# A change to a kernel

A Trainium2 kernel in Tile for eight cores. Each change is traced through the code before it is run; then its result is given, and at the end why.

## The inputs

From the reference program:

~~~python
D_MODEL = 1024
BATCH = 1
SEQ = 256
DEPTH = 1
DA_HEADS = 4
DA_HD = 64
DA_WIDTH = DA_HEADS * 2 * DA_HD
ML_HEADS = 4
ML_HD = 128
ML_WIDTH = ML_HEADS * ML_HD
CONV_W = 4
CHUNK = 64
Q_BLOCK = 128
N_GROUPS = 4
EXPERTS_PER_GROUP = 8
TOP_K = 2
D_EXPERT = 256
EPS = 1e-6
IN_SIZES = (DA_WIDTH, DA_WIDTH, DA_WIDTH,
            2 * ML_WIDTH, ML_WIDTH, ML_WIDTH,
            2 * ML_HEADS,
            D_MODEL, D_MODEL)
N_IN = sum(IN_SIZES)
kernel_name = 'hybrid_diffattn_mlstm_hmoe_adaln'
_drawn_inputs = setup_float32
def setup_float32(seed: int = 0) -> dict:
    key = jax.random.key(0)
    ks = jax.random.split(key, 32)
    L, D, G, E, F = DEPTH, D_MODEL, N_GROUPS, EXPERTS_PER_GROUP, D_EXPERT
    nrm = lambda k, shape, s: jax.random.normal(k, shape, jnp.float32) * s
    f_bias = jnp.broadcast_to(jnp.linspace(3.0, 6.0, ML_HEADS, dtype=jnp.float32), (L, ML_HEADS))
    b_if = jnp.concatenate([nrm(ks[5], (L, ML_HEADS), 0.1),
                            f_bias + nrm(ks[6], (L, ML_HEADS), 0.1)], axis=-1)
    return {
        'x': nrm(ks[0], (BATCH, SEQ, D), 1.0),
        'c': nrm(ks[1], (BATCH, D), 1.0),
        'w_ada': nrm(ks[2], (L, D, 6 * D), 0.5 * D ** -0.5),
        'b_ada': nrm(ks[3], (L, 6 * D), 0.01),
        'norm1': 1.0 + nrm(ks[4], (L, D), 0.02),
        'w_in': nrm(ks[7], (L, D, N_IN), D ** -0.5),
        'b_if': b_if,
        'conv_w': nrm(ks[8], (L, CONV_W, 2 * ML_WIDTH), CONV_W ** -0.5),
        'conv_b': nrm(ks[9], (L, 2 * ML_WIDTH), 0.01),
        'lam_q1': nrm(ks[10], (L, DA_HD), 0.1),
        'lam_k1': nrm(ks[11], (L, DA_HD), 0.1),
        'lam_q2': nrm(ks[12], (L, DA_HD), 0.1),
        'lam_k2': nrm(ks[13], (L, DA_HD), 0.1),
        'diff_norm': 1.0 + nrm(ks[14], (L, 2 * DA_HD), 0.02),
        'mlstm_norm': 1.0 + nrm(ks[15], (L, ML_HD), 0.02),
        'w_br_a': nrm(ks[16], (L, DA_WIDTH, D), DA_WIDTH ** -0.5),
        'w_br_m': nrm(ks[17], (L, ML_WIDTH, D), ML_WIDTH ** -0.5),
        'w_out': nrm(ks[18], (L, D, D), D ** -0.5),
        'norm2': 1.0 + nrm(ks[19], (L, D), 0.02),
        'w_rg': nrm(ks[20], (L, D, G), D ** -0.5),
        'b_rg': nrm(ks[21], (L, G), 0.01),
        'w_re': nrm(ks[22], (L, D, G * E), D ** -0.5),
        'b_re': nrm(ks[23], (L, G * E), 0.01),
        'w_e1': nrm(ks[24], (L, G, E, D, F), D ** -0.5),
        'w_e3': nrm(ks[25], (L, G, E, D, F), D ** -0.5),
        'w_e2': nrm(ks[26], (L, G, E, F, D), F ** -0.5),
        'norm_f': 1.0 + nrm(ks[27], (D,), 0.02),
    }
def setup_float32(seed=0):
    import zlib
    import numpy as np
    out = dict(_drawn_inputs(seed))
    spreads = {}
    factors = {'b_ada': 4.398,
     'norm1': 6.064,
     'conv_b': 64.0,
     'lam_q1': 8.0,
     'lam_q2': 4.417,
     'diff_norm': 8.0,
     'mlstm_norm': 8.0,
     'norm2': 4.487,
     'b_rg': 8.0,
     'b_re': 8.0,
     'norm_f': 9.676}
    for name, (base, spread) in spreads.items():
        noise = np.random.default_rng([zlib.crc32(name.encode()), seed]).standard_normal(out[name].shape)
        drawn = base * np.exp(spread * noise) if base else spread * noise
        out[name] = __import__('jax').numpy.asarray(drawn.astype(out[name].dtype))
    for name, factor in factors.items():
        out[name] = (out[name] * factor).astype(out[name].dtype)
    return out
def setup_inputs():
    return {k: jnp.asarray(v).astype(jnp.bfloat16) for k, v in setup_float32(0).items()}
~~~

## The kernel

This version passes the check below. Parts that the changes do not touch are left out, as marked.

~~~python
import numpy as np
import ml_dtypes
from concourse import mybir
import concourse.bass as bass
F32 = mybir.dt.float32
BF = mybir.dt.bfloat16
F16 = mybir.dt.float16
AF = mybir.ActivationFunctionType
ALU = mybir.AluOpType
AX = mybir.AxisListType
EPS = 1e-6
TAGS = {
    "w2": "A", "htf0": "B", "gt2b": "B", "htf1": "B1", "h2g": "B1", "x_sb": "C", "h2row": "K", "XT": "D", "wada1": "D",
    "eo": "E", "og_": "F", "w_g": "G", "ym": "G",  "fo": "I",
    "xo": "I", "hT": "K", "yr5": "C", "junk2": "L", "gth": "N", "sl": "N", "xg": "K", "w_head": "E",
"t1": "qk", "t2": "W", "o2": "cvx", "h2b": "Pm", "h2": "U", "x2": "raw", "xa": "og", "xs2": "og2",
    "ktmp": "Pt", "dq": "cv", "dk": "th", "sc": "qk", "pr": "W", "A": "Pm", "At": "Pt", "p1": "U",
}
CAP = 64
ALLC = ("core_a", "core_b", "hbm")
GROUPS = [list(range(8))]
def input_shard_spec():
    return {
        "w_ada": (None, ALLC, None),
        "c": (None, ALLC),
        "w_e1": (None, None, ALLC, None, None),
        "w_e3": (None, None, ALLC, None, None),
        "w_e2": (None, None, ALLC, None, None),
    }
def _core_tables():
    s = np.arange(128)
    tabs = np.zeros((8, 128, 640), np.float32)
    small = np.zeros((8, 128, 2), np.float32)
    ok = s[:, None] >= s[None, :]
    d = (s[:, None] - s[None, :]).astype(np.float32)
    for r in range(8):
        slope = 2.0 ** (-8.0 * ((r >> 1) + 1) / 4)
        diag = np.where(ok, -slope * d, -1e30)
        tabs[r] = np.concatenate([diag, -slope * (d + 128), diag, np.where(ok, 0.0, -1e30), ok.T], axis=1)
        small[r, :, 0] = 0.8 * (1 - (r & 1))
        small[r, :, 1] = r & 1
    return tabs.astype(ml_dtypes.bfloat16), small
def _static_tables():
    ident = np.eye(128)
    ones = np.ones((128, 128))
    t16 = np.tile(np.eye(16), (8, 1))
    tri = (np.arange(128)[:, None] < np.arange(128)[None, :]) * 1.0
    iota = np.tile((np.arange(4)[:, None] * 512 + 1 + np.arange(CAP)[None, :]).reshape(-1), (128, 1))
    iota = np.where(((iota - 1) % 512) < 12, iota, -1000)
    jbase = np.tile(np.tile(np.arange(4) * 512 + 1.0, 2), (128, 1))
    a = np.concatenate([ident, ones, t16], axis=1).astype(ml_dtypes.bfloat16)
    b = np.concatenate([tri, iota, jbase], axis=1).astype(np.float16)
    return a, b
def kernel(tc, ins, outs):
    nc = tc.nc
    out = outs[0]
    V, S, P, T, SP = nc.vector, nc.scalar, nc.gpsimd, nc.tensor, nc.sync
    ET = mybir.EngineType
    tabs_t, small_t = (nc.inline_tensor(a, name=n) for a, n in zip(_core_tables(), ("tabs_t", "small_t")))
    ca_t, cb_t = (nc.inline_tensor(a, name=n) for a, n in zip(_static_tables(), ("ca_t", "cb_t")))
    def wait_for(ins_, prev):
        tc.add_manual_dep(ins_.ins, prev.ins.name, mybir.DependencyInfo(mybir.DependencyClass.Sync, mybir.DependencyReason.DATA), reason="pace")
    with tc.sbuf_pool(name="sb", bufs=1) as sb, tc.psum_pool(name="ps", bufs=8) as psp, tc.manual_schedule(engines={ET.PE, ET.Activation, ET.SP, ET.DVE}):
        def psum(dt=F32):
            return psp.tile([128, 512 if dt == F32 else 1024], dt, name="pst", tag="ps")
        def tl(shape, dt=F32, name=None):
            return sb.tile(list(shape), dt, name=name, tag=TAGS.get(name, name))
        def warm(n, cols=256):
            ps = psum()
            for _ in range(n):
                T.matmul(ps[:, 0:cols], lhsT=wz[:, 0:128], rhs=wz[:, 0:cols], start=True, stop=True)
        oneh = tl([1, 128], F16, "oneh")
        wz = tl([128, 256], BF, "wz")
        V.memset(wz[:], 0.0)
        c_sb = tl([128, 1], BF, "c_sb")
        SP.dma_start(out=c_sb[:], in_=ins["c"].rearrange("a b -> b a"))
        wada1 = tl([128, 2048], BF, "wada1")
        SP.dma_start(out=wada1[:], in_=ins["w_ada"][0][:, 0:2048])
        S.preload_act_table_set("natural_log_exp_and_others")
        ca = tl([128, 272], BF, "ca")
        SP.dma_start(out=ca[:], in_=ca_t[:])
        x_sb = tl([128, 2, 1024], BF, "x_sb")
        x2d = ins["x"][0]
        for t in range(2):
            SP.dma_start(out=x_sb[:, t, :], in_=x2d[t * 128:(t + 1) * 128, :])
        rowp = tl([1, 556], BF, "rowp")
        off = 0
        for n, w in (("diff_norm", 128), ("mlstm_norm", 128), ("lam_q1", 64), ("lam_q2", 64), ("lam_k1", 64), ("lam_k2", 64)):
            P.dma_start(out=rowp[0:1, off:off + w], in_=ins[n][0:1, :])
            off += w
        identb, onesb, t16b = ca[:, 0:128], ca[:, 128:256], ca[:, 256:272]
        prow = tl([64, 128], BF, "prow")
        SP.dma_start(out=prow[0:48, :], in_=ins["b_ada"][0].rearrange("(j f) -> j f", f=128))
        SP.dma_start(out=prow[48:56, :], in_=ins["norm1"][0].rearrange("(j f) -> j f", f=128))
        SP.dma_start(out=prow[56:64, :], in_=ins["norm2"][0].rearrange("(j f) -> j f", f=128))
        pid = nc.partition_id()
        hh = nc.s_assert_within(pid >> 1, 0, 3, skip_runtime_bounds_check_because="partition_id() is below 8, so half of it is below 4")
        ff = pid & 1
        w_in = ins["w_in"][0].rearrange("(k p) n -> p k n", p=128)
        w_if = tl([128, 8, 8], BF, "w_if")
        w_head = tl([128, 8, 512], BF, "w_head")
        paced = []
        def load(o, i, eng=SP, depth=4):
            d = eng.dma_start(out=o, in_=i)
            if len(paced) >= depth:
                wait_for(d, paced[-depth])
            paced.append(d)
            return d
        def load_head(i, k0=0, k1=8):
            load(w_head[:, k0:k1, i * 128:(i + 1) * 128], w_in[:, k0:k1, bass.ds(ff * 1536 + hh * 128 + i * 512, 128)])
        load_head(0, 0, 4)
        SP.dma_start(out=w_if[:], in_=w_in[:, :, 3584:3592])
        epsb = tl([128, 3], F32, "epsb")
        V.memset(oneh[:], 1.0)
        V.memset(epsb[:, 0:1], EPS)
        V.memset(epsb[:, 1:2], -0.5)
        V.memset(epsb[:, 2:3], -12.0)
        def rsqrt_act(o, ss, n, tmp):
            S.activation(tmp, ss, AF.Ln, bias=epsb[0:ss.shape[0], 0:1], scale=1.0 / n)
            S.activation(o, tmp, AF.Exp, scale=-0.5)
        sc_t = tl([128, 4], F32, "sc_t")
        S.activation(sc_t[:, 0:1], c_sb[:], AF.Exp, scale=-1.0)
        V.tensor_scalar(sc_t[:, 1:2], sc_t[:, 0:1], 1.0, None, op0=ALU.add)
        V.reciprocal(sc_t[:, 2:3], sc_t[:, 1:2])
        V.tensor_tensor(sc_t[:, 3:4], c_sb[:], sc_t[:, 2:3], op=ALU.mult)
        cs2 = tl([128, 2], BF, "cs2")
        V.tensor_copy(cs2[:, 0:1], sc_t[:, 3:4])
        V.tensor_tensor(cs2[:, 1:2], sc_t[:, 3:4], cs2[:, 0:1], op=ALU.subtract)
        cf = tl([128, 272], F32, "cf")
        V.tensor_copy(cf[:], ca[:])
        identf, onesf, t16f = cf[:, 0:128], cf[:, 128:256], cf[:, 256:272]
        t32 = tl([128, 2, 32], BF, "t32")
        V.memset(t32[:], 0.0)
        for t in range(2):
            V.tensor_copy(t32[:, t, 16 * t:16 * t + 16], t16b)
        def mod_part(w, nb, name):
            ncol = 16 * nb
            ps = psum()
            for j in range(ncol):
                T.matmul(ps[:, 2 * j:2 * j + 2], lhsT=w[:, j * 128:(j + 1) * 128], rhs=cs2[:], start=True, stop=True)
            part = tl([128, ncol], F32, name + "_part")
            V.tensor_reduce(part[:], ps[:, 0:2 * ncol].rearrange("p (j a) -> p j a", a=2), axis=AX.X, op=ALU.add)
            return part
        def mod_rows(part, nb, name):
            ps2 = psum()
            row = tl([16, nb, 128], F32, name + "_row")
            for b in range(nb):
                T.transpose(ps2[0:16, b * 128:(b + 1) * 128], part[:, b * 16:(b + 1) * 16], identf)
            return row, V.tensor_copy(row[:].rearrange("p b f -> p (b f)"), ps2[0:16, 0:nb * 128])
        def mod_send(part, nb, name):
            row, cp = mod_rows(part, nb, name)
            rec = tl([128, nb, 128], F32, name + "_rec")
            with tc.collective(replica_groups=GROUPS, shared_outs=[rec[:]], sems=1, stream=name) as cc:
                inc = cc.remote_dma_broadcast_einops(rec[:].rearrange("p b f -> p (b f)"), row[:].rearrange("p b f -> p (b f)"), remote_sem=cc.sems[0], repeat="R q f -> S (R q) f")
                cc.wait_inc(cc.sems[0], inc, acquire=[rec[:]])
            return rec, cp
        def mod_sum(rec, nb):
            ps = psum()
            for b in range(nb):
                T.matmul(ps[:, b * 16:(b + 1) * 16], lhsT=rec[:, b, :], rhs=t16f, start=True, stop=True)
            return ps
        warm(13)
        rec1, e1_src = mod_send(mod_part(wada1, 1, "e1"), 1, "e1")
# ... lines 164 to 192 left out
        SP.dma_start(out=xo[:], in_=x2d.rearrange("(t s) d -> s t d", t=2)[bass.ds(pid * 16, 16), :, :])
        cb = tl([128, 128 + 4 * CAP + 8], F16, "cb")
        trib, iotab, jbase = cb[:, 0:128], cb[:, 128:128 + 4 * CAP], cb[:, 128 + 4 * CAP:]
        w_br = tl([128, 8, 1024], BF, "w_br")
        for a, n in enumerate(("w_br_a", "w_br_m")):
# ... lines 198 to 208 left out
        load(w_r[:, :, 4:36], ins["w_re"][0].rearrange("(k p) n -> p k n", p=128))
        w13 = tl([128, 4, 2, 8, 256], BF, "w13")
        def load_w13(j, depth=4):
            for a, n in enumerate(("w_e1", "w_e3")):
                src = ins[n][0, j, 0].rearrange("(k p) f -> p k f", p=128)
                for k in range(2):
                    load(w13[:, j, a, 4 * k:4 * k + 4], src[:, 4 * k:4 * k + 4, :], depth=depth)
        for j in range(3):
            load_w13(j, 4 if j < 2 else 3)
# ... lines 218 to 221 left out
        for t in range(2):
            S.activation(junk[:, 0:512], x_sb[:, t, 0:512], AF.Square, accum_out=ssp4[:, 0, t:t + 1])
            V.scalar_tensor_tensor(junk2[:, 0:512], in0=x_sb[:, t, 512:1024], scalar=1.0, in1=x_sb[:, t, 512:1024], op0=ALU.mult, op1=ALU.mult, accum_out=ssp4[:, 1, t:t + 1])
        V.tensor_tensor(ss[:], ssp4[:, 0, :], ssp4[:, 1, :], op=ALU.add)
        rs = tl([128, 4], F32, "rs")
        rsqrt_act(rs[:, 0:2], ss[:], 1024, rs[:, 2:4])
        dg = tl([128, 2, 2, 128], BF, "dg")
        for t in range(2):
            V.tensor_scalar(dg[:, t, 0, :], identb, rs[:, t:t + 1], None, op0=ALU.mult)
        for t in range(2):
            V.scalar_tensor_tensor(dg[:, t, 1, :], in0=identb, scalar=rs[:, t:t + 1], in1=dg[:, t, 0, :], op0=ALU.mult, op1=ALU.subtract)
        psP = psum(BF)
        T.transpose(psP[:, 0:64], prow[0:64, :], identb[0:64, 0:64])
        pT = tl([128, 64], F32, "pT")
        V.tensor_copy(pT[:], psP[:, 0:64])
# ... lines 237 to 239 left out
        def htf(k):
            return htfs[k // 4][:, k % 4, :]
        xps = []
        def x_t(k2):
            ps = psum()
            xps.append(ps)
            for kk in range(2):
                k = 2 * k2 + kk
                for t in range(2):
                    for a in range(2):
                        T.matmul(ps[:, kk * 256 + t * 128:kk * 256 + (t + 1) * 128], lhsT=x_sb[:, t, k * 128:(k + 1) * 128],
                                 rhs=dg[:, t, a, :], start=(a == 0), stop=(a == 1))
        warm(20)
        m1 = mod_sum(rec1, 1)
        b1 = tl([128, 8], F32, "b1")
        s1 = tl([128, 8], F32, "s1")
        V.scalar_tensor_tensor(s1[:], in0=m1[:, 8:16], scalar=1.0, in1=pT[:, 8:16], op0=ALU.add, op1=ALU.add)
        V.tensor_tensor(b1[:], m1[:, 0:8], pT[:, 0:8], op=ALU.add)
        V.tensor_tensor(s1[:], s1[:], pT[:, 48:56], op=ALU.mult)
        x_t(0)
# ... lines 260 to 270 left out
        def proj_a(k, a):
            st = dict(stop=(k == 7 and a == 1), skip_group_check=True)
            first = k == 0 and a == 0
            for t in range(2):
                T.matmul(if_ps[t], lhsT=hT[:, a, k, t * 128:(t + 1) * 128], rhs=wif2[k], start=(first and t == 0), **st)
            T.matmul(q_ps, lhsT=w_head[:, k, 0:128], rhs=hT[:, a, k, :], start=first, **st)
            T.matmul(k_ps, lhsT=w_head[:, k, 128:256], rhs=hT[:, a, k, :], start=first, **st)
        def h_lo(k):
            (P if k in (2, 5) else V).tensor_tensor(hT[:, 1, k, :], htf(k), hT[:, 0, k, :], op=ALU.subtract)
        for k in range(8):
            src = xps[k // 2][:, (k % 2) * 256:(k % 2) * 256 + 256]
            S.activation(htf(k), src, AF.Identity, bias=b1[:, k:k + 1], scale=s1[:, k:k + 1])
            V.tensor_copy(hT[:, 0, k, :], htf(k))
            if k > 0:
# ... lines 285 to 288 left out
            if k == 4:
                T.matmul(rb1[:, 0:512], lhsT=onesb[0:1, :], rhs=rowp[0:1, 0:512], start=True, stop=True)
                T.matmul(rb2, lhsT=onesb[0:1, :], rhs=rowp[0:1, 512:556], start=False, stop=True, skip_group_check=True)
        h_lo(7)
        T.transpose(psP[:, 64:74], crow[0:10, :], identb[0:10, 0:10])
        rowb = tl([128, 556], F32, "rowb")
        S.copy(rowb[:, 0:512], rb1[:, 0:512])
        V.tensor_copy(rowb[:, 512:556], rb2)
        V.tensor_copy(cT[:], psP[:, 64:74])
# ... lines 298 to 302 left out
        for a in range(2):
            P.tensor_scalar(gain[:, 1 + a, :], rowb[:, a * 128:(a + 1) * 128], smallc[:, a:a + 1], None, op0=ALU.mult)
        P.tensor_tensor(gain[:, 0, :], gain[:, 1, :], gain[:, 2, :], op=ALU.add)
        proj_a(6, 1)
        proj_a(7, 1)
        hf = tl([128, 8, 256], F16, "hf")
        for i in range(2):
            P.tensor_copy(hf[:, 4 * i:4 * i + 4, :], htfs[i][:])
        def projR(w, t, c0, ncol, ps, k0=0, k1=8):
            for k in range(k0, k1):
                for a in range(2):
                    T.matmul(ps, lhsT=hT[:, a, k, t * 128:(t + 1) * 128], rhs=w[:, k, c0:c0 + ncol], start=(k == 0 and a == 0), stop=(k == 7 and a == 1))
        raw = tl([128, 2, 128], F32, "raw")
        yst = tl([128, 4, 2], F32, "yst")
# ... lines 317 to 320 left out
        BLK = ((0, 0), (1, 0), (1, 1))
        def scores(ps, lq, rk, start=True):
            T.matmul(ps[:, 128:384], lhsT=lq[:, 128:256], rhs=rk[:, 0:256], start=start, stop=True, skip_group_check=True)
            T.matmul(ps[:, 0:128], lhsT=lq[:, 0:128], rhs=rk[:, 0:128], start=False, stop=True, skip_group_check=True)
        def transposed(mat, mt):
            tp = [psum(), psum()]
            for i in (1, 2):
                T.transpose(tp[1][:, i * 128:(i + 1) * 128], mat[:, i * 128:(i + 1) * 128], identf)
            T.transpose(tp[0][:, 0:128], mat[:, 0:128], identf)
            S.copy(mt[:, 128:384], tp[1][:, 128:384])
            V.tensor_copy(mt[:, 0:128], tp[0][:, 0:128])
        def weighted(mt, o0):
            o1 = psum()[:, 0:128]
            T.matmul(o1, lhsT=mt[:, 128:256], rhs=v_sb[:, 0, :], start=True, stop=False)
            T.matmul(o1, lhsT=mt[:, 256:384], rhs=v_sb[:, 1, :], start=False, stop=True)
            T.matmul(o0, lhsT=mt[:, 0:128], rhs=v_sb[:, 0, :], start=True, stop=True)
            return o0, o1
        gbank = psum()
        T.matmul(gbank[:, 0:1], lhsT=wz[:, 0:128], rhs=wz[:, 0:1], start=True, stop=True)
        JS = ((1, slice(128, 384)), (0, slice(0, 128)))
        def gate(t, k0, k1):
            for k in range(k0, k1):
                T.matmul(gbank[:, t * 256:(t + 1) * 256], lhsT=hf[:, k, t * 128:(t + 1) * 128], rhs=w_g[:, k, :], start=(k == 0), stop=(k == 7))
        with tc.If(ff > 0) as cmp:
            ifv = tl([128, 2, 2], F32, "ifv")
            bif = rowb[:, 548:556][:, bass.ds(hh, 2, step=4)]
            V.tensor_tensor(ifv[:], if_bank[:, 0:4].rearrange("p (t a) -> p t a", t=2), bif.unsqueeze(1).broadcast_to([128, 2, 2]), op=ALU.add)
            lf = tl([128, 4, 2], F32, "lf")
            V.scalar_tensor_tensor(lf[:, 0, :], in0=ifv[:, :, 1], scalar=-1.0, in1=ifv[:, :, 1], op0=ALU.mult, op1=ALU.min)
            cv = tl([128, 2, 256], F32, "cv")
            V.tensor_scalar(cv[:, 0, :], q_ps, cT[:, 3:4], cT[:, 8:9], op0=ALU.mult, op1=ALU.add)
            S.activation(lf[:, 1, :], lf[:, 0, :], AF.Exp)
            S.activation(lf[:, 2, :], lf[:, 1, :], AF.Ln, bias=1.0)
            S.activation(cv[:, 1, :], k_ps, AF.Identity, bias=cT[:, 9:10], scale=cT[:, 7:8])
            S.preload_act_table_set("exp_and_others")
            def tap(a, j):
                sh = 3 - j
                V.scalar_tensor_tensor(cv[:, a, sh:256], in0=(q_ps, k_ps)[a][:, 0:256 - sh], scalar=cT[:, 4 * a + j:4 * a + j + 1], in1=cv[:, a, sh:256], op0=ALU.mult, op1=ALU.add)
# ... lines 359 to 399 left out
            W = tl([128, 384], F32, "W")
# ... lines 401 to 425 left out
        with cmp.Else():
# ... lines 427 to 455 left out
            A = tl([128, 384], F32, "A")
# ... lines 457 to 492 left out
        r2v = rec2[:].rearrange("p b f -> p (b f)")
        with tc.collective(replica_groups=GROUPS, shared_outs=[grec[:], yrec[:], rec2[:]], sems=3, stream="e2") as cc:
            ig = cc.remote_dma_broadcast_einops(grec[:], gth[:].rearrange("p t f -> p (t f)"), remote_sem=cc.sems[0], rearrange="R (S q) f -> S (R q) f")
            iy = cc.remote_dma_broadcast_einops(yrec[:], ymsg[:].rearrange("p a b e -> p (a b e)"), remote_sem=cc.sems[1], rearrange="R (S q) f -> S (R q) f")
# ... lines 497 to 500 left out
        xoT = tl([128, 8, 32], F32, "xoT")
        S.copy(xoT[:].rearrange("p k s -> p (k s)"), xop[:, 0:256])
        S.preload_act_table_set("natural_log_exp_and_others")
        warm(8)
        yps = psum(BF)
        for ab in range(4):
            T.transpose(yps[:, ab * 128:(ab + 1) * 128], yrec[:, ab * 128:(ab + 1) * 128], identb)
        yT = tl([128, 2, 2, 4, 2, 16], BF, "yT")
        V.tensor_copy(yT[:].rearrange("p t b h a q -> p (t b h a q)"), yps[:, 0:512])
        yTv = yT[:].rearrange("p t b h a q -> p a h b t q")
        gpsT = psum(F16)
        idh = tl([128, 128], F16, "idh")
        P.tensor_copy(idh[:], identb)
        bp = [psum(), psum()]
        def branch(c, a):
            for d in range(4):
                for kt in range(4):
                    T.matmul(bp[c][:, (a * 4 + d) * 64:(a * 4 + d + 1) * 64], lhsT=w_br[:, a * 4 + kt, (4 * c + d) * 128:(4 * c + d + 1) * 128], rhs=yTv[:, a, kt], start=(kt == 0), stop=(kt == 3))
# ... lines 519 to 524 left out
        def gated(c):
            pv = bp[c][:].rearrange("p (x b s) -> p x b s", x=8, b=2)
            V.tensor_tensor(t1[:, c].rearrange("p a d s -> p (a d) s"), pv[:, :, 1, :], t2[:, c].rearrange("p a d s -> p (a d) s"), op=ALU.add)
            V.tensor_tensor(t1[:, c], t1[:, c], gT[:, :, 4 * c:4 * c + 4, :], op=ALU.mult)
            V.tensor_tensor(mg[:, c], t1[:, c, 0], t1[:, c, 1], op=ALU.add)
            V.tensor_copy(mT[:, 4 * c:4 * c + 4, 0:32], mg[:, c])
            V.tensor_tensor(mT[:, 4 * c:4 * c + 4, 32:64], mg[:, c], mT[:, 4 * c:4 * c + 4, 0:32], op=ALU.subtract)
        for ta in range(4):
            T.transpose(gpsT[:, ta * 128:(ta + 1) * 128], grec[:, ta * 128:(ta + 1) * 128], idh[:])
# ... lines 534 to 537 left out
        for a in range(2):
            S.activation(gT[:, a].rearrange("p r (t q) -> p r t q", t=2), gv[:, a], AF.Identity, bias=1.0)
        S.copy(t2[:, 0].rearrange("p a d s -> p (a d) s"), bp[0][:].rearrange("p (x b s) -> p x b s", x=8, b=2)[:, :, 0, :])
        S.copy(t2[:, 1].rearrange("p a d s -> p (a d) s"), bp[1][:].rearrange("p (x b s) -> p x b s", x=8, b=2)[:, :, 0, :])
        m2 = mod_sum(rec2, 2)
        m2s = tl([128, 32], F32, "m2s")
        S.copy(m2s[:], m2[:, 0:32])
        P.tensor_tensor(m2s[:], m2s[:], pT[:, 16:48], op=ALU.add)
        gt1 = tl([128, 8], F32, "gt1")
        P.tensor_scalar(gt1[:], m2s[:, 0:8], 0.5, None, op0=ALU.mult)
        sh2, gt2 = m2s[:, 8:16], m2s[:, 24:32]
        s2 = tl([128, 8], F32, "s2")
        P.tensor_scalar(s2[:], m2s[:, 16:24], 1.0, None, op0=ALU.add)
        P.tensor_tensor(s2[:], s2[:], pT[:, 56:64], op=ALU.mult)
        gated(0)
        ops = [psum(), psum()]
        def outp(c):
            for dt in range(8):
                for kt in range(4 * c, 4 * c + 4):
                    T.matmul(ops[c][:, dt * 64:(dt + 1) * 64], lhsT=w_out[:, kt, dt * 128:(dt + 1) * 128], rhs=mT[:, kt, :], start=(kt == 4 * c), stop=(kt == 4 * c + 3))
        outp(0)
        gated(1)
# ... lines 560 to 562 left out
        def bc(t):
            return t[:].unsqueeze(2).broadcast_to([128, 8, 32])
        xa = tl([128, 8, 32], F32, "xa")
        for c in range(2):
            V.tensor_tensor(o2[:, c].rearrange("p d b s -> p d (b s)"), ops[c][:].rearrange("p (d x) -> p d x", d=8), gt1[:].unsqueeze(2).broadcast_to([128, 8, 64]), op=ALU.mult)
            V.tensor_tensor(xa[:], o2[:, c, :, 0, :], xoT[:] if c == 0 else x2[:], op=ALU.add)
            V.tensor_tensor(x2[:], o2[:, c, :, 1, :], xa[:], op=ALU.add)
        sq = tl([128, 8, 32], F32, "sq")
        S.activation(sq[:], x2[:], AF.Square)
        xs2 = tl([128, 8, 32], F32, "xs2")
        V.tensor_tensor(xs2[:], x2[:], bc(s2), op=ALU.mult)
        sqr = tl([128, 32], F32, "sqr")
        V.tensor_reduce(sqr[:], sq[:].rearrange("p k s -> p s k"), axis=AX.X, op=ALU.add)
        warm(10)
        ssp = psum()
# ... lines 578 to 582 left out
        h2b = tl([128, 2, 8, 32], BF, "h2b")
        V.tensor_tensor(h2[:], xs2[:], bc(sh2), op=ALU.add)
        V.tensor_copy(h2b[:, 0], h2[:])
        V.tensor_tensor(h2b[:, 1], h2[:], h2b[:, 0], op=ALU.subtract)
        hps = psum(BF)
        h2row = tl([32, 1024], BF, "h2row")
        for k in range(8):
            T.transpose(hps[0:32, k * 128:(k + 1) * 128], h2b[:, 0, k, :], identb)
        S.copy(h2row[:], hps[0:32, :])
        lps = psum()
        for a in range(2):
            for k in range(8):
                T.matmul(lps[0:32, 0:36], lhsT=h2b[:, a, k, :], rhs=w_r[:, k, :], start=(a == 0 and k == 0), stop=(a == 1 and k == 7))
        L = tl([32, 36], F32, "L")
        V.tensor_tensor(L[:], lps[0:32, 0:36], rowb[0:32, 512:548], op=ALU.add)
        gmx = tl([32, 1], F32, "gmx")
        V.tensor_reduce(gmx[:], L[:, 0:4], axis=AX.X, op=ALU.max)
        pen = tl([32, 4], F32, "pen")
        V.tensor_scalar(pen[:], L[:, 0:4], gmx[:, 0:1], -1e30, op0=ALU.is_lt, op1=ALU.mult)
        gsub = tl([32, 4], F32, "gsub")
        V.tensor_scalar(gsub[:], L[:, 0:4], gmx[:, 0:1], None, op0=ALU.subtract)
        gexp = tl([32, 4], F32, "gexp")
        gs = tl([32, 5], F32, "gs")
        S.activation(gexp[:], gsub[:], AF.Exp, accum_out=gs[:, 2:3])
        em = tl([32, 32], F32, "em")
        V.tensor_tensor(em[:].rearrange("p (g e) -> p g e", g=4), L[:, 4:36].rearrange("p (g e) -> p g e", g=4), pen[:].unsqueeze(2).broadcast_to([32, 4, 8]), op=ALU.add)
        top = tl([32, 8], F32, "top")
        V.max(out=top[:], in_=em[:])
        es = tl([32, 32], F32, "es")
        V.tensor_tensor(gs[:, 0:1], top[:, 1:2], top[:, 0:1], op=ALU.subtract)
        V.tensor_scalar(es[:], em[:], top[:, 0:1], None, op0=ALU.subtract)
        ex = tl([32, 32], F32, "ex")
        S.activation(gs[:, 1:2], gs[:, 0:1], AF.Exp)
        S.activation(ex[:], es[:], AF.Exp)
        S.preload_act_table_set("silu_and_others")
        sl2 = tl([32, 32], F32, "sl2")
        V.scalar_tensor_tensor(gs[:, 3:4], in0=gs[:, 1:2], scalar=1.0, in1=gs[:, 2:3], op0=ALU.add, op1=ALU.mult)
        V.reciprocal(gs[:, 4:5], gs[:, 3:4])
        V.tensor_scalar(sl2[:], em[:], top[:, 1:2], gs[:, 4:5], op0=ALU.is_ge, op1=ALU.mult)
        grow = tl([32, 32], F32, "grow")
        grow_i = V.tensor_tensor(grow[:], ex[:], sl2[:], op=ALU.mult)
        h2g = tl([128, 2, 1024], BF, "h2g")
        for t in range(2):
            with tc.collective(replica_groups=GROUPS, shared_outs=[h2g[:, t, :]], sems=1, stream="e4h%d" % t) as cc:
                inc = cc.remote_dma_broadcast_einops(h2g[:, t, :], h2row[16 * t:16 * t + 16, :], remote_sem=cc.sems[0], repeat="R q f -> S (R q) f")
                cc.wait_inc(cc.sems[0], inc, acquire=[h2g[:, t, :]])
        w2 = tl([128, 4, 2, 1024], BF, "w2")
        for j in range(4):
            src = ins["w_e2"][0, j, 0].rearrange("(k p) d -> p k d", p=128)
            for k in range(2):
                load(w2[:, j, k], src[:, k, :])
                if j == 0:
                    wait_for(paced[-1], grow_i)
            if j == 1:
                load_w13(3)
        gall = tl([128, 2, 32], F32, "gall")
        with tc.collective(replica_groups=GROUPS, shared_outs=[gall[:]], sems=1, stream="e4g") as cc:
            inc = sum(cc.remote_dma_broadcast_einops(gall[:, t, :], grow[16 * t:16 * t + 16, :], remote_sem=cc.sems[0], repeat="R q f -> S (R q) f") for t in range(2))
            cc.wait_inc(cc.sems[0], inc, acquire=[gall[:]])
        gt2b = tl([128, 1024], F32, "gt2b")
        for dh in range(2):
            gp = psum()
            for k in range(4):
                T.matmul(gp[:, k * 128:(k + 1) * 128], lhsT=gt2[:, 4 * dh + k:4 * dh + k + 1].broadcast_to([128, 128]), rhs=identf, start=True, stop=True)
            S.copy(gt2b[:, dh * 512:(dh + 1) * 512], gp[:])
        pps = psum()
        cps = psum()
        T.matmul(pps[:, 0:8], lhsT=oneh[:], rhs=jbase[0:1, :], start=True, stop=False, skip_group_check=True)
        x2b = tl([128, 8, 32], BF, "x2b")
        P.tensor_copy(x2b[:], x2[:])
        warm(8)
        gmine = gall[:].rearrange("p t (j e) -> p (t j) e", e=8)[:, :, bass.ds(pid, 1)].rearrange("p x o -> p (x o)")
        M4 = tl([128, 8], BF, "M4")
        V.tensor_scalar(M4[:], gmine, 0.0, None, op0=ALU.is_gt)
        T.matmul(pps[:, 0:4], lhsT=trib, rhs=M4[:, 0:4], start=False, stop=False, skip_group_check=True)
        T.matmul(pps[:, 4:8], lhsT=onesb, rhs=M4[:, 0:4], start=False, stop=False, skip_group_check=True)
        T.matmul(pps[:, 4:8], lhsT=trib, rhs=M4[:, 4:8], start=False, stop=True, skip_group_check=True)
        for t in range(2):
            T.matmul(cps[:, 0:4], lhsT=onesb, rhs=M4[:, 4 * t:4 * t + 4], start=(t == 0), stop=(t == 1))
        over = tl([1, 6], F32, "over")
        S.activation(over[:, 0:4], cps[0:1, 0:4], AF.Relu, bias=epsb[0:1, 2:3], accum_out=over[:, 4:5])
        yp = {}
        for t in range(2):
            for dh in range(2):
                yp[t, dh] = psum()
                for i in range(2):
                    T.matmul(yp[t, dh][:, i * 256:(i + 1) * 256], lhsT=wz[:, 0:128], rhs=wz[:], start=(i == 0), stop=False, skip_group_check=True)
        gsum = tl([128, 2], F32, "gsum")
        V.tensor_reduce(gsum[:], gmine.rearrange("p (t j) -> p t j", t=2), axis=AX.X, op=ALU.add)
        pos = tl([128, 2, 4], F32, "pos")
        slot = tl([128, 2], F32, "slot")
        for t in range(2):
            V.scalar_tensor_tensor(pos[:, t, :], in0=pps[:, t * 4:t * 4 + 4], scalar=1.0, in1=M4[:, t * 4:t * 4 + 4], op0=ALU.mult, op1=ALU.mult, accum_out=slot[:, t:t + 1])
        NS = 4 * CAP
        XT = tl([128, 8, NS], BF, "XT")
        GT = tl([128, 2, 2, 128], BF, "GT")
        def mask(slot, m):
            for t in range(2):
                V.tensor_scalar(m[:, t, :], iotab, slot[:, t:t + 1], None, op0=ALU.is_equal)
        def mask_g(slot, m):
            for t in range(2):
                V.tensor_scalar(m[:, t, :], iotab, slot[:, t:t + 1], gsum[:, t:t + 1], op0=ALU.is_equal, op1=ALU.mult)
        def gather(Sm):
            for k2 in range(4):
                gp = psum()
                for kk in range(2):
                    k = 2 * k2 + kk
                    for t in range(2):
                        T.matmul(gp[:, kk * NS:(kk + 1) * NS], lhsT=h2g[:, t, k * 128:(k + 1) * 128], rhs=Sm[:, t, :], start=(t == 0), stop=(t == 1))
                dst = XT[:, 2 * k2:2 * k2 + 2, :].rearrange("p k s -> p (k s)")
                if k2 % 2 == 1:
                    V.tensor_copy(dst, gp[:])
                else:
                    S.copy(dst, gp[:])
        def gates_t(SG):
            ps = psum(BF)
            for pr_ in range(2):
                for t in range(2):
                    T.transpose(ps[:, (pr_ * 2 + t) * 128:(pr_ * 2 + t + 1) * 128], SG[:, t, pr_ * 128:(pr_ + 1) * 128], identb)
            return ps
        hid = tl([128, 4, 2, CAP], BF, "hid")
        sl = tl([128, 4, 2, CAP], F32, "sl")
        eo = tl([128, 2, 1024], BF, "eo")
        ym = tl([128, 2, 2, 512], BF, "ym")
        def ffn1(j, hid_):
            fp = psum()
            for k in range(8):
                for w in range(2):
                    for f in range(2):
                        T.matmul(fp[:, (w * 2 + f) * CAP:(w * 2 + f + 1) * CAP], lhsT=w13[:, j, w, k, f * 128:(f + 1) * 128], rhs=XT[:, k, j * CAP:(j + 1) * CAP], start=(k == 0 and w == 0 and f == 0), stop=(k == 7), skip_group_check=True)
            S.activation(sl[:, j].rearrange("p f s -> p (f s)"), fp[:, 0:2 * CAP], AF.Silu)
            V.tensor_tensor(hid_[:, j].rearrange("p f s -> p (f s)"), sl[:, j].rearrange("p f s -> p (f s)"), fp[:, 2 * CAP:4 * CAP], op=ALU.mult)
        def ffn2(pr_, dh, hid_, eo_):
            op = psum()
            for f in range(2):
                for jj in range(2):
                    j = pr_ * 2 + jj
                    T.matmul(op[jj * 64:(jj + 1) * 64, :], lhsT=hid_[:, j, f, :], rhs=w2[:, j, f, dh * 512:(dh + 1) * 512], start=(f == 0), stop=(f == 1), skip_group_check=True)
            if dh == 0:
                V.tensor_tensor(eo_[:, 0:512], op[:], gt2b[:, 0:512], op=ALU.mult)
            else:
                S.copy(eo_[:, 512:1024], op[:])
        def scat(t, dh, pr_, gt_, eo_, stop=False):
            T.matmul(yp[t, dh][:], lhsT=gt_[:, pr_, t, :], rhs=eo_[:, dh * 512:(dh + 1) * 512], start=False, stop=stop, skip_group_check=True)
        def overflow(p):
            slotp = tl([128, 2], F32, "slotp")
            V.tensor_scalar(slotp[:], slot[:], float(-12 * p), None, op0=ALU.add)
            mask(slotp, Smx)
            mask_g(slotp, SGx)
            gather(Smx)
            ps = gates_t(SGx)
            S.copy(GT[:].rearrange("p a t s -> p (a t s)"), ps[:, 0:512])
            for pr_ in range(2):
                for jj in range(2):
                    ffn1(2 * pr_ + jj, hid)
                for dh in range(2):
                    ffn2(pr_, dh, hid, eo[:, 0])
                for t in range(2):
                    for dh in range(2):
                        scat(t, dh, pr_, GT, eo[:, 0])
            if p < 3:
                left = tl([1, 6], F32, "left%d" % p)
                S.activation(left[:, 0:4], over[:, 0:4], AF.Relu, bias=epsb[0:1, 2:3], accum_out=left[:, 4:5])
                S.copy(over[:, 0:4], left[:, 0:4])
                with tc.If(positive(left) > 0):
                    overflow(p + 1)
        def positive(a):
            return nc.values_load(a[0:1, 4:5].bitcast(mybir.dt.int32), min_val=0, max_val=0x7F000000, skip_runtime_bounds_check_because="the bits of a float of 0 or more")
        Sm = tl([128, 2, NS], BF, "Sm")
        SG = tl([128, 2, NS], BF, "SG")
        Smx = tl([128, 2, NS], BF, "Smx")
        SGx = tl([128, 2, NS], BF, "SGx")
        mask(slot, Sm)
        with tc.If(positive(over) > 0):
            overflow(1)
        gather(Sm)
        mask_g(slot, SG)
        ffn1(0, hid)
        gtps = gates_t(SG)
        S.copy(GT[:].rearrange("p a t s -> p (a t s)"), gtps[:, 0:512])
        ffn1(1, hid)
        ffn1(2, hid)
        ffn2(0, 0, hid, eo[:, 0])
        ffn2(0, 1, hid, eo[:, 0])
        ffn1(3, hid)
        for t in range(2):
            for dh in range(2):
                scat(t, dh, 0, GT, eo[:, 0])
        ffn2(1, 0, hid, eo[:, 1])
        ffn2(1, 1, hid, eo[:, 1])
        for dh in range(2):
            for t in range(2):
                scat(t, dh, 1, GT, eo[:, 1], stop=True)
                if dh == 0:
                    S.copy(ym[:, 0, t, :], yp[t, dh][:])
                else:
                    V.tensor_tensor(ym[:, 1, t, :], yp[t, dh][:], gt2b[:, 512:1024], op=ALU.mult)
        yr5 = tl([128, 2, 2, 512], BF, "yr5")
        fs = tl([32, 4], F32, "fs")
        xg = tl([32, 1024], BF, "xg")
        fo = tl([32, 1024], BF, "fo")
        x3 = []
        def gain_f(dh):
            V.tensor_tensor(xg[:, dh * 512:(dh + 1) * 512], x3[dh], gf[:, dh * 512:(dh + 1) * 512], op=ALU.mult)
        for dh in range(2):
            x3.append(psum()[0:32, :])
            for k in range(4):
                T.matmul(x3[dh][:, k * 128:(k + 1) * 128], lhsT=x2b[:, 4 * dh + k, :], rhs=identb, start=(k == 0), stop=False, skip_group_check=True)
        warm(12)
        for dh in range(2):
            with tc.collective(replica_groups=GROUPS, shared_outs=[yr5[:, dh]], sems=1, stream="e5%d" % dh) as cc:
                inc = cc.remote_dma_broadcast_einops(yr5[:, dh].rearrange("p t f -> p (t f)"), ym[:, dh].rearrange("p t f -> p (t f)"), remote_sem=cc.sems[0], rearrange="R (S q) f -> S (R q) f")
                cc.wait_inc(cc.sems[0], inc, acquire=[yr5[:, dh]])
            for t in range(2):
                T.matmul(x3[dh], lhsT=t32[:, t, :], rhs=yr5[:, dh, t, :], start=False, stop=(t == 1), skip_group_check=True)
            S.activation(junk[0:32, dh * 512:(dh + 1) * 512], x3[dh], AF.Square, scale=1.0 / 32, accum_out=fs[:, dh:dh + 1])
            if dh == 0:
                gain_f(0)
        V.scalar_tensor_tensor(fs[:, 2:3], in0=fs[:, 0:1], scalar=EPS, in1=fs[:, 1:2], op0=ALU.add, op1=ALU.add)
        P.tensor_tensor(fs[:, 3:4], fs[:, 2:3], epsb[0:32, 1:2], op=ALU.pow)
        gain_f(1)
        S.activation(fo[:, 0:256], xg[:, 0:256], AF.Copy, scale=fs[:, 3:4])
        V.tensor_scalar(fo[:, 256:1024], xg[:, 256:1024], fs[:, 3:4], None, op0=ALU.mult)
        og_ = tl([128, 2, 1024], BF, "og_")
        ov_ = out[0].rearrange("(t p) d -> t p d", p=128)
        for t in range(2):
            with tc.collective(replica_groups=GROUPS, shared_outs=[og_[:, t, :]], sems=1, stream="e6%d" % t) as cc:
                inc = cc.remote_dma_broadcast_einops(og_[:, t, :], fo[16 * t:16 * t + 16, :], remote_sem=cc.sems[0], repeat="R q f -> S (R q) f")
                cc.wait_inc(cc.sems[0], inc, acquire=[og_[:, t, :]])
            SP.dma_start(out=ov_[t], in_=og_[:, t, :])
~~~

## The check

Each version is built for the chip and then run in the instruction-level simulator with its race detector on. The run must end, and the outputs must be finite and agree with the reference within bounds. A version can fail by a data race, a semaphore race, a deadlock, NaN or inf, wrong values, a read of memory that it has not written, or a refusal by the build. The simulator fills memory that was never written with NaN and refuses most reads of bytes that still belong to an earlier tile. Tile gives a tile its slot at its first write; tiles of one tag take their slots in the order in which the code first writes them, while other ready work may be reordered; a deadlock over slots is found when the kernel is built. The race detector takes semaphore waits and drains, with what follows from them, as order. Queue order serves between TensorE's matmuls and transposes, except in the row-tile case below; on another engine it does not order a compute instruction's write after an earlier compute instruction's read, whatever the distance. It also counts as data races, when nothing orders them, two engines on one PSUM bank and 32-partition quadrant, reads included; two matmuls from different row tiles of one tiling mode into one bank and quadrant; and two Pool instructions in which different Q7 cores both read or both write the same 16 partitions, the cores being counted from each operand's start partition. A wait on an engine's compute instruction covers its earlier compute instructions. Most reads of SBUF or PSUM bytes last written under another tensor's name are refused, padding included.

## Change 1, to the kernel above

~~~diff
--- before.py
+++ after.py
@@ -724,37 +724,43 @@
                 S.copy(eo_[:, 512:1024], op[:])
         def scat(t, dh, pr_, gt_, eo_, stop=False):
             T.matmul(yp[t, dh][:], lhsT=gt_[:, pr_, t, :], rhs=eo_[:, dh * 512:(dh + 1) * 512], start=False, stop=stop, skip_group_check=True)
-        def overflow(p):
-            slotp = tl([128, 2], F32, "slotp")
-            V.tensor_scalar(slotp[:], slot[:], float(-12 * p), None, op0=ALU.add)
-            mask(slotp, Smx)
-            mask_g(slotp, SGx)
-            gather(Smx)
-            ps = gates_t(SGx)
-            S.copy(GT[:].rearrange("p a t s -> p (a t s)"), ps[:, 0:512])
-            for pr_ in range(2):
-                for jj in range(2):
-                    ffn1(2 * pr_ + jj, hid)
-                for dh in range(2):
-                    ffn2(pr_, dh, hid, eo[:, 0])
+        def overflow():
+            over_g = tl([128, 2, 8], F32, "over_g")
+            V.tensor_tensor(over_g[:, 0, :], pps[:, 0:8], jbase, op=ALU.subtract)
+            V.scalar_tensor_tensor(over_g[:, 1, :], in0=over_g[:, 0, :], scalar=12.0, in1=gmine, op0=ALU.is_ge, op1=ALU.mult)
+            for t in range(2):
+                tp = psum(BF)
+                for k in range(8):
+                    T.transpose(tp[:, k * 128:(k + 1) * 128], h2g[:, t, k * 128:(k + 1) * 128], identb)
+                V.tensor_copy(XT[:, :, t * 128:(t + 1) * 128], tp[:].rearrange("p (k s) -> p k s", k=8))
+            hd = hid[:].rearrange("p j f s -> p (j f s)")
+            slf = sl[:].rearrange("p j f s -> p (j f s)")
+            sums = [psum(), psum()]
+            for j in range(4):
+                tp = psum(BF)
                 for t in range(2):
-                    for dh in range(2):
-                        scat(t, dh, pr_, GT, eo[:, 0])
-            if p < 3:
-                left = tl([1, 6], F32, "left%d" % p)
-                S.activation(left[:, 0:4], over[:, 0:4], AF.Relu, bias=epsb[0:1, 2:3], accum_out=left[:, 4:5])
-                S.copy(over[:, 0:4], left[:, 0:4])
-                with tc.If(positive(left) > 0):
-                    overflow(p + 1)
-        def positive(a):
-            return nc.values_load(a[0:1, 4:5].bitcast(mybir.dt.int32), min_val=0, max_val=0x7F000000, skip_runtime_bounds_check_because="the bits of a float of 0 or more")
+                    fp = psum()
+                    for k in range(8):
+                        T.matmul(fp[:], lhsT=XT[:, k, t * 128:(t + 1) * 128], rhs=w13[:, j, :, k, :], start=(k == 0), stop=(k == 7))
+                    S.activation(slf[:, 0:256], fp[:, 0:256], AF.Silu)
+                    V.scalar_tensor_tensor(hd[:, 0:256], in0=fp[:, 256:512], scalar=over_g[:, 1, 4 * t + j:4 * t + j + 1], in1=slf[:, 0:256], op0=ALU.mult, op1=ALU.mult)
+                    for f in range(2):
+                        T.transpose(tp[:, (2 * t + f) * 128:(2 * t + f + 1) * 128], hd[:, f * 128:(f + 1) * 128], identb)
+                ht = ym[:, 0].rearrange("p t f -> p (t f)")
+                V.tensor_copy(ht[:, 0:512], tp[:, 0:512])
+                for t in range(2):
+                    for f in range(2):
+                        for dh, o in ((0, sums[t]), (1, yp[t, 1])):
+                            T.matmul(o[:], lhsT=ht[:, (2 * t + f) * 128:(2 * t + f + 1) * 128], rhs=w2[:, j, f, dh * 512:(dh + 1) * 512], start=(dh == 0 and j == 0 and f == 0), stop=(dh == 0 and j == 3 and f == 1), skip_group_check=True)
+            for t in range(2):
+                V.tensor_tensor(eo[:, 0, t * 512:(t + 1) * 512], sums[t][:], gt2b[:, 0:512], op=ALU.mult)
+                T.matmul(yp[t, 0][:], lhsT=identb, rhs=eo[:, 0, t * 512:(t + 1) * 512], start=False, stop=False, skip_group_check=True)
         Sm = tl([128, 2, NS], BF, "Sm")
         SG = tl([128, 2, NS], BF, "SG")
-        Smx = tl([128, 2, NS], BF, "Smx")
-        SGx = tl([128, 2, NS], BF, "SGx")
         mask(slot, Sm)
-        with tc.If(positive(over) > 0):
-            overflow(1)
+        any_over = nc.values_load(over[0:1, 4:5].bitcast(mybir.dt.int32), min_val=0, max_val=0x7F000000, skip_runtime_bounds_check_because="the bits of a float of 0 or more")
+        with tc.If(any_over > 0):
+            overflow()
         gather(Sm)
         mask_g(slot, SG)
         ffn1(0, hid)
~~~

### Trace

1. Hunk list.
 - `overflow(p)` becomes `overflow()`. The recursion, `slotp`, `left%d`, `Smx`, `SGx` and the helper `positive` go.
 - New SBUF tile `over_g` [128,2,8] F32 (64 bytes per partition), under its own tag.
 - `pps`, `jbase` and `gmine` get a new reader inside the branch.
 - `h2g` is transposed into `XT`. `hid`, `sl`, `eo[:, 0]` and `ym[:, 0]` serve as staging.
 - New PSUM tiles of tag `ps`: two `tp` for the transposes, `sums` (2), one `tp` per j, one `fp` per (j, t).
 - `any_over` is loaded from `over[0:1, 4:5]` and guards a single call.

2. Which tokens go to the branch? `pps[:, 0:8]` is opened by `oneh` x `jbase[0:1, :]`, which puts j*512+1 in every partition. Then `trib` adds the exclusive rank for t=0, and `onesb` plus `trib` add the rank for t=1. The last of these has stop=True and precedes the branch. Subtracting `jbase` leaves the rank, exact in F32 because 1537 plus a rank below 256 is small. `scalar=12.0 ... is_ge` times `gmine` gives the gate where rank >= 12 and zero elsewhere. The main path keeps iota entries with `((iota-1) % 512) < 12`, so it takes ranks 0 to 11. The two sets are disjoint and complete.

3. Are the operands of these two lines legal and written? `jbase` is a slice of `cb`, which holds 128 rows of F16 (`np.tile(..., (128, 1))`), and its row 0 already feeds a matmul. Its load is in a left-out part; it targets all of `cb` as far as the printed use of `trib` and `iotab` on 128 partitions shows. The first line has one PSUM input and one SBUF input. The second has two SBUF inputs, both starting at partition 0. `gmine` is [128,8] in (t j) order, written by the `e4g` collective.

4. Token order. `h2g` and `gall` are both filled by "R q f -> S (R q) f", so partition 16R+q is the same token in both. Transpose k=0, t=0 puts h2g[:,0,0:128] into tp columns 0:128; k=7 fills 896:1024. That is 1024 BF elements, 2 KiB, one bank. `XT[:, :, t*128:(t+1)*128]` is [128,8,128], and t=1 ends at 256 = NS. All of XT is written before it is read.

5. `fp` by hand, j=0, t=0. `lhsT=XT[:, k, 0:128]` is [d, token] and `rhs=w13[:, 0, :, k, :]` is [128,2,256], 512 columns. So fp columns 0:256 hold the e1 product and 256:512 the e3 product. The printed `branch` matmuls also give a multi-dimensional moving operand to a flat output, so element counts decide. Start at k=0, stop at k=7: eight trips close the group. Silu goes to `slf[:, 0:256]`; then e3 times over_g times silu goes to `hd[:, 0:256]`. The scalar column is 4t+j: 0 for (0,0), 6 for (t=1, j=2), 7 at the end. This agrees with (t j). `in0` is PSUM and `in1` is SBUF, so only one tensor comes from PSUM.

6. Second product. The transposes put [f, token] blocks at (2t+f)*128, four blocks over 0:512, all four written before `V.tensor_copy(ht[:, 0:512], tp[:, 0:512])`. The output matmul for t=1, f=1 takes block 3 with `w2[:, j, 1, ...]`. Contraction is over 128 values of f, which is right.

7. Accumulation flags. `sums[t]` starts at j=0, f=0 and stops at j=3, f=1. Each sits in its own bank, so the start of one cannot clear the bits of the other. The Trainium skill says a first matmul clears the bits of its whole bank and quadrants, so `yp` must not share one; every `psum()` is a full bank. `yp[t, 1]` receives start=False on top of the `wz` zeros, whose first matmul (i == 0) cleared the bank and whose second set the remaining columns. `yp[t, 0]` receives the identity product of eo.

8. Is gt2b applied once? For dh=0, `sums * gt2b[:, 0:512]` is staged in eo and added; the main path also scales eo for dh=0 and copies `yp[t,0]` unscaled. For dh=1 nothing is scaled here, and the end multiplies `yp[t,1]` by `gt2b[:, 512:1024]`. Once each.

9. Do the staging tiles collide with later use? `ym` is now first written inside the branch, in tag G after `w_g`; the printed `gate` reads of `w_g` are earlier. `ym[:, 0]` is fully rewritten by `S.copy(ym[:, 0, t, :], ...)` before it is sent. `hid`, `sl`, `XT` and `eo` were first written inside the old branch too and are rewritten afterwards. Repeated writes of hd, slf and ht are separated from their readers by the semaphores Tile generates; no manual wait was removed.

10. PSUM slots. Question: does tag `ps`, with 8 banks, deadlock? `yp` holds 4 throughout. In j=0 the order of first writes is fp(0), tp, fp(1), sums[0], sums[1]. From j=1 on, `yp` and `sums` hold 6. fp(t=0) makes 7 and tp makes 8 at most. fp(t=1) needs the slot of fp(t=0), whose readers are Silu and the V multiply. Both precede the transposes into tp, so that slot is free. Then yp 4, sums 2, tp and fp come to exactly 8. j=3 repeats this.

11. Does `pps` make it 9? Its last reader is the first line of `overflow()`. After that read nothing names it, so it can be freed before fp(t=1) of j=1. If its release were put off until the branch ends, fp(t=1) at j=1 would find yp 4, sums 2, tp and pps: eight held. tp is freed only after transposes that depend on that fp, a cycle. The printed lines do not settle where a release falls when the last accessor lies in a conditional. This stays as the one open doubt. `cps` is read only before the branch.

12. Engine-level order. PE writes and the V and S reads of one bank are in true dependency chains: fp to Silu to V, tp to copy, sums to eo. Silu and the V multiply on one fp bank are ordered through slf. All matmuls use the full 128 rows, so there are no differing row tiles. Pool gains no instruction. `any_over` reads the same accumulator word as `positive(over)` did. The act table set stays `silu_and_others`.

13. Weighing. Arithmetic, layouts, flags and first writes all close. The riskiest new access is the read of `pps` inside the branch. Its last write, `T.matmul(pps[:, 4:8], lhsT=trib, rhs=M4[:, 4:8], start=False, stop=True`, comes before it; its slot leaves exactly 8 banks if it is freed at that read. The forecast is a pass, with a slot deadlock at the build as the main alternative.

Verdict before the run: it passes the check (chance of passing: 69 in 100).

### Result

The version deadlocked.

~~~text
concourse.bass_interp.DeadlockException: Deadlock detected!
Tile pst_1272 (needed by I-1273, InstMatmult from kernel.py::744) is waiting for a slot of tag 'ps' of pool 'ps' (bufs=8); all of that tag's slots are held by pst_1138, pst_1161, pst_1164, pst_1167, pst_1170, pst_1220, pst_1221, pst_1258.
If the tiles on a line above must be live at the same time, raise bufs= for their tag or give some of them another tag.
Core 0, ins I-1274, InstMatmult from kernel.py::744 deadlocked waiting for instruction I-1273, InstMatmult from kernel.py::744 to start in instruction I-1274
Core 0, ins I-1275, InstMatmult from kernel.py::744 deadlocked waiting for instruction I-1274, InstMatmult from kernel.py::744 to start in instruction I-1275
Core 0, ins I-1281, InstActivation from kernel.py::745 deadlocked waiting for instruction I-1280, InstMatmult from kernel.py::744 to complete in instruction I-1281
Core 0, ins I-1282, InstTensorScalarPtr from kernel.py::746 deadlocked waiting for instruction I-1281, InstActivation from kernel.py::745 to complete in instruction I-1282
Core 0, ins I-1282, InstTensorScalarPtr from kernel.py::746 deadlocked waiting for instruction I-1280, InstM
~~~

## Trying a fix

Step 11 left this open. pst_1138 is `pps`, pst_1161 to pst_1170 are `yp`, pst_1220 and pst_1221 `sums`, pst_1258 the `tp` of j=1; pst_1272 is its `fp` at t=1. Reading `pps` before the branch leaves no accessor inside to delay its release.

~~~diff
--- before.py
+++ after.py
@@ -725,7 +725,7 @@
         def scat(t, dh, pr_, gt_, eo_, stop=False):
             T.matmul(yp[t, dh][:], lhsT=gt_[:, pr_, t, :], rhs=eo_[:, dh * 512:(dh + 1) * 512], start=False, stop=stop, skip_group_check=True)
+        over_g = tl([128, 2, 8], F32, "over_g")
+        V.tensor_tensor(over_g[:, 0, :], pps[:, 0:8], jbase, op=ALU.subtract)
         def overflow():
-            over_g = tl([128, 2, 8], F32, "over_g")
-            V.tensor_tensor(over_g[:, 0, :], pps[:, 0:8], jbase, op=ALU.subtract)
             V.scalar_tensor_tensor(over_g[:, 1, :], in0=over_g[:, 0, :], scalar=12.0, in1=gmine, op0=ALU.is_ge, op1=ALU.mult)
             for t in range(2):
~~~

The last access of `pps` now precedes the branch, so at j=1 the tag holds four `yp`, two `sums`, `tp` and one `fp`: exactly eight. The next `fp` takes the slot of the previous one, whose readers do not wait for it. `over_g` keeps its own 64 bytes and the ranks are unchanged. The remaining risk is a value fault or race in the branch that the deadlock hid. Chance of passing: 84 in 100.

The patched version passed the check.

The pass confirms that with `pps` last read before the branch, the build finds a slot for every `ps` tile. The printed code implies that at least one core took the branch: 256 tokens with two experts each make 512 choices over 32 experts, 16 on average, so some expert has more than 12, as long as no chosen gate rounds to zero. The patched version was not run on a chip. The patch cures the fault and writes no manual wait. What it gives up is small: the subtraction into `over_g[:, 0, :]` now executes even when `any_over` is 0.

## Why change 1 failed

The deciding rule is that a tile written before an If and last read inside it keeps its slot past that read. The failing run shows this for `pps`, and the pass after only that read was moved bears it out. A release put off until the If ends is the likely mechanism. Before the change the last readers of `pps` were the two `pos` instructions, ahead of the branch, and `overflow(p)` never named it.

On a chip. The build stops while the instructions are being ordered, so no program exists and nothing reaches a chip.

The trace in hindsight. Step 11 laid out the cycle that the build reported, down to `fp(t=1)` at j=1. Yet it first said "After that read nothing names it, so it can be freed before fp(t=1) of j=1", a release inside the conditional assumed without support, and then left the point as an open doubt. Step 13 weighed the assumption above the alternative, which it did name.

The printed code gave reason to weigh it the other way. `pps` is written before `with tc.If(any_over > 0):`, its last reader moved inside, and the count of exactly eight in step 10 left no margin for a tile carried in from outside.

The patched version passed with the products, flags and staging of steps 4 to 9 unchanged. No second fault showed.

To carry over. When a change makes an If body the last reader of a tile written before the If, count that tile's slot as held throughout the body. Then recount the PSUM peak at the tightest trip, here `fp` at j=1, t=1.
